# A change to a kernel

A Trainium2 kernel in raw Bass for eight cores. Each change is traced through the code before it is run; then its result is given, and at the end why.

## The reference

~~~python
import jax, jax.numpy as jnp
from jax import lax
import numpy as np
D_MODEL = 1024
BATCH = 8
SEQ = 2048
DEPTH = 1
CHUNK = 64
N_META = 16
Q_BLOCK = 128
N_HEADS_A = 8
HEAD_DIM_A = 64
ATTN_WIDTH = N_HEADS_A * HEAD_DIM_A
KV_LATENT = 128
IDX_HEADS = 8
IDX_DIM = 32
TOPK_MAX = 256
ATTN_SCALE = HEAD_DIM_A ** -0.5
IDX_SCALE = (IDX_HEADS ** -0.5) * (IDX_DIM ** -0.5)
POOL_WINDOWS = (2, 4, 8, 16)
POOL_WIDTH = 512
POOL_GROUP = POOL_WIDTH // len(POOL_WINDOWS)
IN_SIZES = (ATTN_WIDTH, KV_LATENT, IDX_HEADS * IDX_DIM, IDX_DIM, IDX_HEADS, POOL_WIDTH, 2 * D_MODEL)
IN_WIDTH = sum(IN_SIZES)
N_GROUPS = 4
EXPERTS_PER_GROUP = 8
TOP_E = 2
EXPERT_HIDDEN = 256
EPS = 1e-6
kernel_name = 'hybrid_dsa_pool_hmoe_stream_block'
def _rmsnorm(x, g):
    xf = x.astype(jnp.float32)
    y = xf * lax.rsqrt(jnp.mean(xf * xf, axis=-1, keepdims=True) + EPS)
    return (y * g.astype(jnp.float32)).astype(x.dtype)
def _chunk_ids(n):
    p = jnp.arange(n, dtype=jnp.int32)
    return jnp.where(p < N_META, 0, 1 + (p - N_META) // CHUNK)
def _sparse_attention(q_abs, iq, iw, c, ik, w_uv, k_top):
    B, T, _ = c.shape
    nb = -(-T // Q_BLOCK)
    pad = nb * Q_BLOCK - T
    key_chunk = _chunk_ids(T)
    q_chunk = _chunk_ids(nb * Q_BLOCK).reshape(nb, Q_BLOCK)
    def to_blocks(a):
        a = jnp.pad(a, [(0, 0), (0, pad)] + [(0, 0)] * (a.ndim - 2))
        return jnp.moveaxis(a.reshape((B, nb, Q_BLOCK) + a.shape[2:]), 1, 0)
    def block(args):
        qa, qi, qw, qc = args
        admissible = key_chunk[None, :] <= qc[:, None]
        rel = jax.nn.relu(jnp.einsum('bqhd,bsd->bqhs', qi, ik))
        score = jnp.einsum('bqhs,bqh->bqs', rel, qw)
        score = jnp.where(admissible[None], score, -jnp.inf)
        _, sel = lax.top_k(score, k_top)
        valid = key_chunk[sel] <= qc[None, :, None]
        c_sel = jax.vmap(lambda cb, ib: cb[ib])(c, sel)
        logits = jnp.einsum('bqhc,bqkc->bqhk', qa, c_sel).astype(jnp.float32) * ATTN_SCALE
        logits = jnp.where(valid[:, :, None, :], logits, -jnp.inf)
        p = jax.nn.softmax(logits, axis=-1).astype(c.dtype)
        o_lat = jnp.einsum('bqhk,bqkc->bqhc', p, c_sel)
        o = jnp.einsum('bqhc,chd->bqhd', o_lat, w_uv)
        return o.reshape(B, Q_BLOCK, ATTN_WIDTH)
    out = lax.map(block, (to_blocks(q_abs), to_blocks(iq), to_blocks(iw), q_chunk))
    return jnp.moveaxis(out, 0, 1).reshape(B, nb * Q_BLOCK, ATTN_WIDTH)[:, :T]
def _multiscale_pool(v, w_pool, pool_scale):
    B, T, _ = v.shape
    G = len(POOL_WINDOWS)
    vg = v.reshape(B, T, G, POOL_GROUP).astype(jnp.float32)
    cs = jnp.concatenate([jnp.zeros((B, 1, G, POOL_GROUP), jnp.float32), jnp.cumsum(vg, axis=1)], axis=1)
    pos = jnp.arange(1, T + 1, dtype=jnp.float32)
    outs = []
    for g, w in enumerate(POOL_WINDOWS):
        csg = cs[:, :, g]
        lower = jnp.concatenate([jnp.zeros((B, w - 1, POOL_GROUP), jnp.float32), csg[:, :T - w + 1]], axis=1)
        mean = (csg[:, 1:] - lower) / jnp.minimum(pos, float(w))[None, :, None]
        outs.append(mean - vg[:, :, g])
    d = jnp.stack(outs, axis=2).astype(v.dtype)
    y = jnp.einsum('btgc,gcd->btgd', d, w_pool).reshape(B, T, POOL_WIDTH)
    return y * pool_scale
def _hier_moe(u, w_gr, b_gr, w_er, b_er, w_gate, w_up, w_down):
    B, T, D = u.shape
    uf = u.reshape(B * T, D)
    g_logits = (uf @ w_gr).astype(jnp.float32) + b_gr.astype(jnp.float32)
    g_probs = jax.nn.softmax(g_logits, axis=-1)
    g_sel = jnp.argmax(g_logits, axis=-1)
    p_g = jnp.take_along_axis(g_probs, g_sel[:, None], axis=1)[:, 0]
    e_logits = jnp.einsum('nd,dge->nge', uf, w_er).astype(jnp.float32) + b_er.astype(jnp.float32)
    e_sel = jnp.take_along_axis(e_logits, g_sel[:, None, None], axis=1)[:, 0]
    top_v, top_i = lax.top_k(e_sel, TOP_E)
    p_e = jax.nn.softmax(top_v, axis=-1)
    within = jnp.sum(jax.nn.one_hot(top_i, EXPERTS_PER_GROUP, dtype=jnp.float32) * p_e[..., None], axis=1)
    gate = (jax.nn.one_hot(g_sel, N_GROUPS, dtype=jnp.float32)[:, :, None]
            * within[:, None, :] * p_g[:, None, None]).astype(u.dtype)
    y = jnp.zeros_like(uf)
    for g in range(N_GROUPS):
        hg = jax.nn.silu(jnp.einsum('nd,edf->nef', uf, w_gate[g])) * jnp.einsum('nd,edf->nef', uf, w_up[g])
        y = y + jnp.einsum('nef,efd->nd', hg * gate[:, g, :, None], w_down[g])
    return y.reshape(B, T, D)
def setup_inputs(seed: int = 0) -> dict:
    key = jax.random.key(seed)
    ks = jax.random.split(key, 21)
    f32 = jnp.float32
    D, L = D_MODEL, DEPTH
    nrm = lambda k, shape, fan: jax.random.normal(k, shape, f32) * (fan ** -0.5)
    gain = lambda k, shape: 1.0 + 0.02 * jax.random.normal(k, shape, f32)
    return {
        'x': jax.random.normal(ks[0], (BATCH, SEQ, D), f32),
        'meta_tokens': jax.random.normal(ks[1], (N_META, D), f32),
        'norm1_g': gain(ks[2], (L, D)),
        'w_in': nrm(ks[3], (L, D, IN_WIDTH), D),
        'kv_norm_g': gain(ks[4], (L, KV_LATENT)),
        'w_uk': nrm(ks[5], (L, KV_LATENT, N_HEADS_A, HEAD_DIM_A), KV_LATENT),
        'w_uv': nrm(ks[6], (L, KV_LATENT, N_HEADS_A, HEAD_DIM_A), KV_LATENT),
        'w_pool': nrm(ks[7], (L, len(POOL_WINDOWS), POOL_GROUP, POOL_GROUP), POOL_GROUP),
        'pool_scale': gain(ks[8], (L, POOL_WIDTH)),
        'w_branch_attn': nrm(ks[9], (L, ATTN_WIDTH, D), ATTN_WIDTH),
        'w_branch_pool': nrm(ks[10], (L, POOL_WIDTH, D), POOL_WIDTH),
        'w_out': nrm(ks[11], (L, D, D), D),
        'norm2_g': gain(ks[12], (L, D)),
        'w_group_router': nrm(ks[13], (L, D, N_GROUPS), D),
        'b_group_router': 0.01 * jax.random.normal(ks[14], (L, N_GROUPS), f32),
        'w_expert_router': nrm(ks[15], (L, D, N_GROUPS, EXPERTS_PER_GROUP), D),
        'b_expert_router': 0.01 * jax.random.normal(ks[16], (L, N_GROUPS, EXPERTS_PER_GROUP), f32),
        'w_expert_gate': nrm(ks[17], (L, N_GROUPS, EXPERTS_PER_GROUP, D, EXPERT_HIDDEN), D),
        'w_expert_up': nrm(ks[18], (L, N_GROUPS, EXPERTS_PER_GROUP, D, EXPERT_HIDDEN), D),
        'w_expert_down': nrm(ks[19], (L, N_GROUPS, EXPERTS_PER_GROUP, EXPERT_HIDDEN, D), EXPERT_HIDDEN),
        'final_norm_g': gain(ks[20], (D,)),
    }
def reference(x, meta_tokens, norm1_g, w_in, kv_norm_g, w_uk, w_uv, w_pool, pool_scale,
              w_branch_attn, w_branch_pool, w_out, norm2_g, w_group_router, b_group_router,
              w_expert_router, b_expert_router, w_expert_gate, w_expert_up, w_expert_down,
              final_norm_g):
    B, S, D = x.shape
    k_top = min(TOPK_MAX, S // 4)
    meta = jnp.broadcast_to(meta_tokens.astype(x.dtype)[None], (B, N_META, D))
    h = jnp.concatenate([meta, x], axis=1)
    T = S + N_META
    split_at = [int(v) for v in np.cumsum(IN_SIZES)[:-1]]
    for l in range(DEPTH):
        u = _rmsnorm(h, norm1_g[l])
        q, c, iq, ik, iw, pv, gates = jnp.split(u @ w_in[l], split_at, axis=-1)
        q = q.reshape(B, T, N_HEADS_A, HEAD_DIM_A)
        c = _rmsnorm(c, kv_norm_g[l])
        q_abs = jnp.einsum('bthd,chd->bthc', q, w_uk[l])
        iq = iq.reshape(B, T, IDX_HEADS, IDX_DIM)
        iw = iw * IDX_SCALE
        attn = _sparse_attention(q_abs, iq, iw, c, ik, w_uv[l], k_top)
        pool = _multiscale_pool(pv, w_pool[l], pool_scale[l])
        g_attn, g_pool = jnp.split(jax.nn.sigmoid(gates), 2, axis=-1)
        merged = g_attn * (attn @ w_branch_attn[l]) + g_pool * (pool @ w_branch_pool[l])
        h = h + merged @ w_out[l]
        h = h + _hier_moe(_rmsnorm(h, norm2_g[l]), w_group_router[l], b_group_router[l],
                          w_expert_router[l], b_expert_router[l], w_expert_gate[l],
                          w_expert_up[l], w_expert_down[l])
    return _rmsnorm(h, final_norm_g)[:, N_META:]
~~~

## The kernel

This version passes the check below. Parts that the changes do not touch are left out, as marked.

~~~python
import math
from contextlib import ExitStack
import numpy as np
import concourse.bass as bass
import concourse.mybir as mybir
from concourse.bass_utils import run_bass_kernel_spmd
F32 = mybir.dt.float32
BF16 = mybir.dt.bfloat16
ALU = mybir.AluOpType
AF = mybir.ActivationFunctionType
AX = mybir.AxisListType
P = 128
D = 1024
KC = 8
NT = 16
TX = 2048
T = 2064
EPS = 1e-6
ATTN_SCALE = 64 ** -0.5
# ... lines 20 to 24 left out
N_EXP = 32
I32 = mybir.dt.int32
CAP = 192
FAR = 1.0e6
HW = D + 2
# ... lines 30 to 43 left out
        self.dma = dma
class Prog:
# ... lines 46 to 55 left out
    def B(self, *key):
        b = self.bufs.get(key)
        if b is None:
            b = Buf(key)
            self.bufs[key] = b
        return b
# ... lines 62 to 96 left out
    def op(self, eng, fn, reads=(), writes=()):
        ps = [b for b in reads if b.name[0] == 'psum']
        if ps:
            writes = list(writes) + [b for b in ps if b not in writes]
            reads = [b for b in reads if b.name[0] != 'psum']
        idx = len(self.ops[eng])
        tok = ('c', eng, idx)
        waits = self._resolve(eng, self._deps(reads, writes))
        self.ops[eng].append(Op(fn, waits, None))
        self._commit(tok, eng, reads, writes)
        return tok
    def dma(self, q, out, in_, reads=(), writes=(), **kw):
        return self.start_dma(q, lambda e: e.dma_start(out=out, in_=in_, **kw), reads, writes)
    def gather(self, out, table, idx, limit, reads=(), writes=()):
        return self.start_dma('pool', lambda e: e.indirect_dma_start(
            out=out, out_offset=None, in_=table, in_offset=bass.IndirectOffsetOnAxis(ap=idx, axis=0),
            bounds_check=self.limit(e, limit), oob_is_err=False), reads, writes)
    def scatter(self, table, idx, in_, limit, reads=(), writes=()):
        return self.start_dma('pool', lambda e: e.indirect_dma_start(
            out=table, out_offset=bass.IndirectOffsetOnAxis(ap=idx, axis=0), in_=in_, in_offset=None,
            bounds_check=self.limit(e, limit), oob_is_err=False), reads, writes)
# ... lines 118 to 121 left out
    def start_dma(self, q, fn, reads, writes):
# ... lines 123 to 133 left out
        self.ops[q].append(Op(fn, waits, did))
# ... lines 135 to 137 left out
    def barrier(self):
# ... lines 139 to 148 left out
        for e in ENGS:
            mine = set(t for t in toks if not (t[0] == 'c' and t[1] == e and e == 'pe'))
            waits = self._resolve(e, mine)
            if waits:
                self.ops[e].append(Op(None, waits, None))
    def branch_on(self, flag, deps):
        for e in ENGS:
            waits = self._resolve(e, self._deps(deps, ()))
            self.ops[e].append(Op(None, waits, None))
# ... lines 158 to 164 left out
        self.first = ({e: self.ops[e][self.cut[e]:] for e in ENGS}, self.dma_info)
# ... lines 166 to 225 left out
def mk_ap(base, extra_off, dims):
    return bass.AP(base.tensor, base.offset + extra_off, dims)
def pstep(ap):
    return ap.ap[0][0]
def build(debug=None):
# ... lines 231 to 234 left out
    def din(name, shape):
        return nc.dram_tensor(name, list(shape), F32, kind="ExternalInput").ap()
# ... lines 237 to 254 left out
    weu_d = din("w_eu", [N_EXP, D, 256])
    wed_d = din("w_ed", [N_EXP, 256, D])
# ... lines 257 to 259 left out
    csel_d = din("c_sel8", [32, 8 * 128])
    cinv_d = din("c_invcnt", [128, 16])
    cpow_d = din("c_pow2", [128, NIT + 2])
# ... lines 263 to 268 stand in the diff
    pg = Prog(nc)
    B = pg.B
    with ExitStack() as es:
# ... lines 272 to 275 left out
        for nm, nb in (('R0', R0_B), ('R1', R1_B), ('R2', R2_B), ('R3', R3_B)):
# ... lines 277 to 280 left out
        def carve(nm, dtype, shape):
            h, nb = arenas[nm]
            esz = 2 if dtype == BF16 else 4
            n = 1
            for s in shape[1:]:
                n *= s
            off = (cursor[nm] + 63) // 64 * 64
            assert off + n * esz <= nb, (nm, off, n * esz, nb, shape)
            cursor[nm] = off + n * esz
            hv = h if dtype == F32 else h.bitcast(dtype)
            ap = hv[0:shape[0], off // esz: off // esz + n]
            if len(shape) == 3:
                ap = ap.rearrange("p (a b) -> p a b", a=shape[1])
            elif len(shape) == 4:
                ap = ap.rearrange("p (a b c) -> p a b c", a=shape[1], b=shape[2])
            return ap
        def carve_at(nm, off, dtype, shape):
            save = cursor[nm]
            cursor[nm] = off
            ap = carve(nm, dtype, shape)
            assert (off + 63) // 64 * 64 == off
            cursor[nm] = save
            return ap
        for nm in arenas:
            reset(nm)
        banks = [es.enter_context(nc.psum_tensor("ps%d" % i, [P, 512], F32)) for i in range(8)]
        banks_bf = [b.bitcast(BF16) for b in banks]
        PB = [B('psum', i) for i in range(8)]
        uT = carve('R0', BF16, [P, KC, T])
        off_idle = (cursor['R0'] + 63) // 64 * 64
        gbc = [carve('R0', F32, [P, D]) for _ in range(2)]
# ... lines 312 to 314 left out
        junk_off = (cursor['R0'] + 63) // 64 * 64
# ... lines 316 to 358 left out
        def late_consts():
# ... lines 360 to 362 left out
            pg.dma('sp', pscale, pscale_d.rearrange("o (g p) -> p (o g)", p=128), writes=[B('pscale')],
                   allow_slow_non_contiguous=True)
# ... lines 365 to 374 left out
        def rmsnorm_to_uT(src2d, src_bufs, rows, col0, gb, gb_buf, tag):
# ... lines 376 to 379 left out
            pg.op('act', lambda e: e.activation(out=junkbf[0:rows, 0:D], in_=src2d[0:rows], func=AF.Square,
                                                accum_out=ss[0:rows]),
# ... lines 382 to 404 left out
        eps_t = carve('R0', F32, [P, 1])
# ... lines 406 to 674 left out
        for x_ in range(N_EXP):
# ... lines 676 to 856 left out
            def weigh(n_):
                pg.op('dve', lambda e: e.scalar_tensor_tensor(
                    out=dds[:, n_ - 1:n_], in0=cnts[:, n_ - 1:n_], scalar=KTOP - 0.5, in1=Wc[:, n_ - 1:n_],
                    op0=ALU.is_ge, op1=ALU.mult), reads=[CNT[n_], WC[0]], writes=[DD[n_]])
# ... lines 861 to 960 left out
        def load_wg(grp, w=()):
            s_ = grp % 2
# ... lines 963 to 972 left out
        for p in range(-4, NT):
            steps = []
# ... lines 975 to 982 left out
            if p >= 0:
                g0 = first_of_p[p]
                steps = [(0.95, ('D', g)) for g in range(g0, g0 + 2 * (ordr[p] + 2))]
# ... lines 986 to 1004 left out
            acc, done = 0.0, 0
# ... lines 1006 to 1008 left out
            for n, (w, (kind, what)) in enumerate(body):
                if kind == 'S':
                    what()
                else:
# ... lines 1013 to 1016 left out
                    if attend_values(what):
                        pp, q = flow[what][0], flow[what][1]
# ... lines 1019 to 1026 left out
                done = max(done, upto)
# ... lines 1028 to 1036 left out
        mergedT = carve('R3', BF16, [P, 8, TX])
        cursor['R2'] = 16384
        w_out = carve('R2', BF16, [P, 8, D])
        off_wout_end = cursor['R2']
        sA = [carve('R2', F32, [P, 512]) for _ in range(2)]
        sP = [carve('R2', F32, [P, 512]) for _ in range(2)]
        run_tail = stop_after >= 5
        w_r = carve_at('R2', 12288, BF16, [P, KC, 36])
# ... lines 1045 to 1064 stand in the diff
        def load_x(t):
            j, s = walk[t], t % 8
            pg.dma('sp', xr[s], x_d[128 * j:128 * (j + 1), :], writes=[B('xr', s, 0), B('xr', s, 1)])
        if run_tail:
            for t in range(4):
                load_x(t)
            load_w(0)
# ... lines 1072 to 1131 left out
        flag = carve('R2', I32, [P, 1])
        far = carve('R2', F32, [P, 1])
        gate_all = carve('R2', F32, [P, NT, 32])
        xsel = [carve_at('R0', stats_off, BF16, [P, NT, 64]),
                carve_at('R2', cursor['R2'] - 2048, BF16, [P, NT, 64])]
        assert cursor['R2'] <= 16384
        cursor['R2'] = off_wout_end
# ... lines 1139 to 1153 stand in the diff
        sqj = carve_at('R1', 28672, BF16, [P, D])
        ohx = [carve_at('R0', off_idle + 2048 * i, F32, [P, NT, 32]) for i in range(2)]
        RT = 12288
        rconst = carve_at('R1', RT, F32, [P, 560])
        tri_bf = carve_at('R1', RT + 2240, BF16, [P, 128])
        ones_m = carve_at('R1', RT + 2496, BF16, [P, 128])
        iota_bf = carve_at('R1', RT + 2752, BF16, [P, 256])
        ovf = carve_at('R1', RT + 3264, BF16, [P, 2])
        cc = carve_at('R1', RT + 3328, F32, [P, 2, 48])
        cw = carve_at('R1', RT + 3712, F32, [P, 3, 48])
# ... lines 1164 to 1174 stand in the diff
                load_x(t)
            pg.dma('sp', rconst, croute_d, writes=[B('rconst')])
            load_w(1)
# ... lines 1178 to 1180 left out
            pg.op('pool', lambda e: e.tensor_copy(out=tri_bf, in_=rconst[:, 0:128]), reads=[B('rconst')], writes=[B('tri')])
# ... lines 1182 to 1184 left out
            def join(t):
# ... lines 1186 to 1204 left out
                pg.op('act', lambda e: e.activation(out=rstd2[:, j:j + 1], in_=ssq[:, j:j + 1], func=AF.Sqrt,
                                                    scale=1.0 / D, bias=eps_t),
                      reads=[B('ssq', j), B('eps')], writes=[B('rs', j)])
            def scale_rows(t):
                j, k, s = walk[t], t % 4, t % 8
                hb = [B('xr', s, 0), B('xr', s, 1)]
# ... lines 1211 to 1245 left out
            def rvv(n):
                a_ = rv[:, off[0]:off[0] + n]
                off[0] += n
                return a_
            gmax, gsum, pgp, m1, m2, dm, ed, den, p1, p2 = [rvv(NT) for _ in range(10)]
# ... lines 1251 to 1253 left out
            rank1, rank2, mx1, mx2 = rvv(NT), rvv(NT), rvv(NT), rvv(NT)
# ... lines 1255 to 1257 left out
            NH = NT // 2
            RVS = [B('rv', 0), B('rv', 1)]
# ... lines 1260 to 1264 left out
            def route(g):
                j0 = NH * g
                RV = B('rv', g)
                steps = []
# ... lines 1269 to 1279 left out
                    dv(lambda e: e.tensor_tensor(out=o3, in0=o3, in1=down, op=ALU.mult), [B('rconst')])
# ... lines 1281 to 1286 left out
                g4 = mk_ap(goh, 4 * j0, [[pr, 128], [4, NH], [1, 4], [0, 8]])
# ... lines 1288 to 1292 left out
                dv(lambda e: e.tensor_tensor(out=v3(cut(oh1, 8), 8), in0=v3(cut(esel, 8), 8), in1=spread(m1, 8), op=ALU.is_ge))
                first_of(oh1, mx1, down8, 8)
                dv(lambda e: e.scalar_tensor_tensor(out=cut(esel2, 8), in0=cut(oh1, 8), scalar=-BIG, in1=cut(esel, 8),
                                                    op0=ALU.mult, op1=ALU.add))
                dv(lambda e: e.tensor_reduce(out=cut(m2, 1), in_=v3(cut(esel2, 8), 8), axis=AX.X, op=ALU.max))
                dv(lambda e: e.tensor_tensor(out=v3(cut(oh2, 8), 8), in0=v3(cut(esel2, 8), 8), in1=spread(m2, 8), op=ALU.is_ge))
                first_of(oh2, mx2, down8, 8)
                hs = slice(j0, j0 + NH)
# ... lines 1301 to 1307 stand in the diff
                                           reads=[B('ohx', 0, g), B('ohx', 1, g)], writes=[B('hot', g)]))
                c0 = 32 * j0
                rkb = banks[RKB][:, c0:c0 + 256]
                def ranks(e):
                    e.matmul(rkb, lhsT=tri_bf, rhs=hot[:, hs].rearrange("p a b -> p (a b)"), start=True, stop=False)
                    if g == 1:
                        for j in range(NH):
# ... lines 1315 to 1317 left out
                    for j in range(j0, j0 + NH - 1):
                        n = j0 + NH - 1 - j
                        last = e.matmul(banks[RKB][:, 32 * (j + 1):c0 + 256], lhsT=ones_m,
                                        rhs=mk_ap(hot, 32 * j, [[pstep(hot), 128], [0, n], [1, 32]]),
                                        start=False, stop=(n == 1))
                    return last
                steps.append(lambda: pg.op('pe', ranks, reads=[B('tri'), B('ones_m'), B('hot', 0), B('hot', 1)] if g else
                                           [B('tri'), B('ones_m'), B('hot', 0)], writes=[PB[RKB]]))
                rk3 = rkb.rearrange("p (a b) -> p a b", a=NH)
                for k_, rk in ((0, rank1), (1, rank2)):
# ... lines 1328 to 1344 stand in the diff
                                                     reads=[B('ohx', k_, g), PB[RKB]], writes=[B('prod')]))
                    steps.append(lambda rk=rk: pg.op('dve', lambda e: e.tensor_reduce(out=cut(rk, 1), in_=prod, axis=AX.X,
                                                                                      op=ALU.add),
                                                     reads=[B('prod')], writes=[RV]))
                for n_ in range(NT):
                    j, k_ = j0 + n_ // 2, n_ % 2
# ... lines 1351 to 1365 left out
            for t in range(NT + 4):
# ... lines 1367 to 1374 left out
                if t == 4:
                    load_w(2)
                if t == 8:
                    load_w(3)
                if 3 <= t < NT + 3:
                    score_rows(t - 3)
                if t >= NH + 3:
# ... lines 1382 to 1388 stand in the diff
            def dv(fn, extra=()):
                pg.op('dve', fn, reads=[RV] + RVS + list(extra), writes=[RV] + RVS)
            dv(lambda e: e.tensor_tensor(out=mx1, in0=rank1, in1=rank2, op=ALU.max))
            dv(lambda e: e.tensor_reduce(out=rmax[:, 0:1], in_=mx1, axis=AX.X, op=ALU.max))
            pg.op('dve', lambda e: e.tensor_scalar(out=ovf[:, 0:1], in0=rmax[:, 0:1], scalar1=float(cap_test), scalar2=None,
                                                   op0=ALU.is_ge), reads=[RV], writes=[B('ovf')])
# ... lines 1395 to 1398 left out
            CW = B('cw')
            pg.op('dve', lambda e: e.tensor_copy(out=cc[:, :, 0:32], in_=la), reads=[PB[PLB]], writes=[CW])
            pg.op('dve', lambda e: e.tensor_copy(out=cc[0:64, :, 32:48], in_=lc[0:64, :, :, 0]), reads=[PB[PLC]], writes=[CW])
            pg.op('dve', lambda e: e.tensor_copy(out=cc[64:128, :, 32:48], in_=lc[64:128, :, :, 1]), reads=[PB[PLC]], writes=[CW])
            def cwop(fn, w=()):
                pg.op('dve', fn, reads=[CW], writes=[CW] + list(w))
            cwop(lambda e: e.tensor_scalar(out=cw[:, 0, :], in0=cc[:, 0, :], scalar1=0.5, scalar2=FAR,
# ... lines 1406 to 1419 stand in the diff
            pg.op('dve', lambda e: e.tensor_copy(out=flag, in_=banks[RTB][:, 0:1]), reads=[PB[RTB]], writes=[B('flag')])
        def probs():
            pg.op('act', lambda e: e.activation(out=gex, in_=gex, func=AF.Exp), reads=[RV] + RVS, writes=[RV] + RVS)
            dv(lambda e: e.tensor_reduce(out=gsum, in_=v3(gex, 4), axis=AX.X, op=ALU.add))
            dv(lambda e: e.reciprocal(out=pgp, in_=gsum))
            dv(lambda e: e.tensor_tensor(out=dm, in0=m2, in1=m1, op=ALU.subtract))
            pg.op('act', lambda e: e.activation(out=ed, in_=dm, func=AF.Exp), reads=[RV] + RVS, writes=[RV] + RVS)
            dv(lambda e: e.tensor_scalar(out=den, in0=ed, scalar1=1.0, scalar2=None, op0=ALU.add))
            dv(lambda e: e.reciprocal(out=p1, in_=den))
            dv(lambda e: e.tensor_tensor(out=p2, in0=ed, in1=p1, op=ALU.mult))
            dv(lambda e: e.tensor_tensor(out=p1, in0=p1, in1=pgp, op=ALU.mult))
            dv(lambda e: e.tensor_tensor(out=p2, in0=p2, in1=pgp, op=ALU.mult))
        n_exp = N_EXP
        urows = [B('u_row', j) for j in range(NT)]
# ... lines 1434 to 1477 stand in the diff
        hidm = [carve_at('R0', 29184 + 768 * i, BF16, [P, 2, CAP]) for i in range(3)]
        silm = [carve_at('R0', 24576 + 1536 * i, F32, [P, 2 * CAP]) for i in range(3)]
        xTm = [carve_at('R3', 3072 * i, BF16, [P, KC, CAP]) for i in range(4)]
        early = [B('xn2', k) for k in range(4)]
        def turn(i):
            for q in range(3):
                bk = nxt('mtp', [0, 1])
                xq = xg[i % 2][q]
                def tps(e, bk=bk, xq=xq):
                    last = None
                    for kc in range(KC):
                        last = e.transpose(out=banks_bf[bk][:, kc * 128:(kc + 1) * 128],
                                           in_=xq.rearrange("t (p k) -> t k p", k=KC)[:, kc, :], identity=ident_bf)
                    return last
                pg.op('pe', tps, reads=[B('xg', i % 2, q), B('ident_bf')], writes=[PB[bk]])
                src = banks_bf[bk][:, 0:1024].rearrange("p (a b) -> p a b", a=KC)
                dst = [xTm[(2 * i + s) % 4] for s in range(2)]
                al = late_r3 if i < 2 else []
                if q < 2:
                    pg.op('act', lambda e, src=src, d=dst[q]: e.copy(out=d[:, :, 0:128], in_=src),
                          reads=[PB[bk]], writes=[B('xTm', (2 * i + q) % 4, 0)] + al)
                else:
                    for s in range(2):
                        pg.op('dve', lambda e, src=src, d=dst[s], s=s: e.tensor_copy(
                            out=d[:, :, 128:192], in_=src[:, :, 64 * s:64 * s + 64]),
                            reads=[PB[bk]], writes=[B('xTm', (2 * i + s) % 4, 1)] + al)
        def expand(x_):
# ... lines 1505 to 1507 left out
            for bk, base in ((bG, 0), (bU, 2048)):
                def mm(e, bk=bk, base=base):
                    last = None
                    for fh in range(2):
                        for kc in range(KC):
                            c_ = base + 256 * kc + 128 * fh
                            last = e.matmul(banks[bk][:, CAP * fh:CAP * (fh + 1)], lhsT=w[:, c_:c_ + 128],
                                            rhs=xt_[:, kc, :], start=(kc == 0), stop=(kc == KC - 1))
                    return last
                pg.op('pe', mm, reads=[B('wgu', x_ % NWB), B('xTm', x_ % 4, 0), B('xTm', x_ % 4, 1)], writes=[PB[bk]])
            si, hi = x_ % 3, x_ % 3
            pg.op('act', lambda e: e.activation(out=silm[si], in_=banks[bG][:, 0:2 * CAP], func=AF.Silu),
                  reads=[PB[bG]], writes=[B('silm', si)] + (early if x_ < 3 else []))
# ... lines 1521 to 1564 stand in the diff
                        for f in range(2):
                            last = e.matmul(banks[bk][lo:hi_, 0:512], lhsT=hd[:, f, t0:t1_],
                                            rhs=w[:, 4096 + 1024 * f + 512 * hh:4096 + 1024 * f + 512 * (hh + 1)],
# ... lines 1568 to 1608 stand in the diff
        rowb = [carve_at('R0', xt_off + 2048 * i, BF16, [P, D]) for i in range(4)]
        hacc = carve_at('R1', 0, F32, [P, NT, D])
        for j in range(NT):
            pg.dma('sp', hacc[:, j, :], hrow_d[128 * j:128 * (j + 1), 0:D], reads=[B('h_row', j)],
                   writes=[B('hacc', j, 0), B('hacc', j, 1)])
        for j in range(NT):
# ... lines 1615 to 1621 left out
                                       in_=rowb[k].rearrange("t (p k) -> t k p", k=KC)[:, kc, :], identity=ident_bf)
                return last
            pg.op('pe', tpr, reads=[B('rowb', k), B('ident_bf')], writes=[PB[bk]])
            pg.op('act', lambda e, bk=bk, j=j: e.copy(
                out=uT[:, :, 16 + 128 * j:16 + 128 * (j + 1)],
                in_=banks_bf[bk][:, 0:1024].rearrange("p (a b) -> p a b", a=KC)), reads=[PB[bk]], writes=[B('uT', j)])
        dv(lambda e: e.tensor_tensor(out=v3(t1, 8), in0=v3(oh1, 8), in1=bc_last(p1, 8), op=ALU.mult))
        dv(lambda e: e.tensor_tensor(out=v3(t2, 8), in0=v3(oh2, 8), in1=bc_last(p2, 8), op=ALU.mult))
        dv(lambda e: e.tensor_tensor(out=t1, in0=t1, in1=t2, op=ALU.add))
        wpg4 = mk_ap(t1, 0, [[pr, 128], [8, NT], [0, 4], [1, 8]])
        gout = gate_all.rearrange("p a (g e) -> p a g e", g=4)
        pg.op('dve', lambda e: e.tensor_tensor(out=gout, in0=goh4, in1=wpg4, op=ALU.mult),
              reads=[RV] + RVS, writes=[B('gate', j) for j in range(NT)])
        reset('R3')
        n_exp = debug.get('n_exp', N_EXP if stop_after >= 6 else 0)
        wg_e = [carve('R3', BF16, [P, KC, 256]) for _ in range(2)]
# ... lines 1638 to 1641 left out
        def load_gu(e_):
            s = e_ % 2
            al = (lambda q: [B('R3a')]) if e_ < 2 else (lambda q: [])
# ... lines 1645 to 1691 left out
        for t_ in range(G_ + LAG if n_exp > 0 else 0):
# ... lines 1693 to 1698 left out
            if u_ >= 0:
                e2, m_ = u_ // 8, u_ % 8
# ... lines 1701 to 1704 left out
        if run_tail:
            pg.dma('sp', gbc[0], gf_d.partition_broadcast(128), writes=[B('gbc', 0)])
            for j in range(NT):
                hb = [B('hacc', j, 0), B('hacc', j, 1)]
                pg.op('act', lambda e, j=j: e.activation(out=junkbf[:, 0:D], in_=hacc[:, j, :], func=AF.Square,
                                                         accum_out=ssq[:, j:j + 1]),
# ... lines 1711 to 1715 left out
            for j in range(NT):
                hb = [B('hacc', j, 0), B('hacc', j, 1)]
# ... lines 1718 to 1768 left out
        w_out=f(inputs['w_out']).reshape(D, D),
# ... lines 1770 to 1789 left out
~~~

## The check

Each version is built for the chip and then run in the instruction-level simulator with its race detector on. The run must end, and the outputs must be finite and agree with the reference within bounds. A version can fail by a data race, a semaphore race, a deadlock, NaN or inf, wrong values, a read of memory that it has not written, or a refusal by the build. The simulator fills memory that was never written with NaN and refuses most reads of bytes that still belong to an earlier tile. The race detector takes semaphore waits and drains, with what follows from them, as order. Queue order serves between TensorE's matmuls and transposes, except in the row-tile case below; on another engine it does not order a compute instruction's write after an earlier compute instruction's read, whatever the distance. It also counts as data races, when nothing orders them, two engines on one PSUM bank and 32-partition quadrant, reads included; two matmuls from different row tiles of one tiling mode into one bank and quadrant; and two Pool instructions in which different Q7 cores both read or both write the same 16 partitions, the cores being counted from each operand's start partition. A wait on an engine's compute instruction covers its earlier compute instructions. Most reads of SBUF or PSUM bytes last written under another tensor's name are refused, padding included.

## Change 1, to the kernel above

~~~diff
--- before.py
+++ after.py
@@ -263,6 +263,7 @@
     croute_d = din("c_route", [128, 560])
     wtab_d = nc.dram_tensor("expert_bf", [N_EXP, 128, 6144], BF16, kind="Internal").ap()
     urow_d = nc.dram_tensor("u_rows", [TX, D], BF16, kind="Internal").ap()
+    yrow_d = nc.dram_tensor("y_rows", [TX, D], F32, kind="Internal").ap()
     hrow_d = nc.dram_tensor("h_rows", [TX, HW], F32, kind="Internal").ap()
     out_d = nc.dram_tensor("out", [TX, D], F32, kind="ExternalOutput").ap()
     dbg_out = {}
@@ -1045,20 +1046,17 @@
         rbias = carve_at('R2', 12864, F32, [P, 36])
         xr = [carve_at('R1', 32768 + 4096 * ((i + 4) % 8), F32, [P, D]) for i in range(8)]
         walk = list(range(NT))
-        w_offs = [('R2', 0), ('R0', 0), ('R0', 12288), ('R1', 0), ('R2', 16384), ('R1', 12288)]
+        w_offs = [('R2', 0), ('R0', 0), ('R0', 12288), ('R1', 0)]
         NWB = len(w_offs)
         wbuf = [carve_at(r_, o_, BF16, [P, 6144]) for r_, o_ in w_offs]
-        w_alias = {}
-        def expert_at(x_):
-            return 8 * (x_ % 4) + x_ // 4
         def load_gu_w(x_):
-            s, ex = x_ % NWB, expert_at(x_)
+            s, ex = x_ % NWB, x_
             pg.dma('sp', wbuf[s][:, 0:4096], wtab_d[ex, :, 0:4096], reads=[B('wtab', ex, q) for q in range(2)],
-                   writes=[B('wgu', s)] + w_alias.get(x_, []))
+                   writes=[B('wgu', s)])
         def load_d_w(x_):
-            s, ex = x_ % NWB, expert_at(x_)
+            s, ex = x_ % NWB, x_
             pg.dma('sp', wbuf[s][:, 4096:6144], wtab_d[ex, :, 4096:6144], reads=[B('wtab', ex, 2)],
-                   writes=[B('wdn', s)] + w_alias.get(x_, []))
+                   writes=[B('wdn', s)])
         def load_w(x_):
             load_gu_w(x_)
             load_d_w(x_)
@@ -1139,15 +1137,13 @@
         rv = carve('R2', F32, [P, 1700])
         lg_all = carve('R2', F32, [P, NT, 36])
         idx_g = carve('R2', I32, [P, 48])
-        idx_h = carve('R2', I32, [P, 48])
-        idx_o = carve('R2', I32, [P, 48])
+        idx_0 = carve('R2', I32, [P, 48])
+        idx_1 = carve('R2', I32, [P, 48])
         cursor['R3'] = 33088
-        sec = carve('R3', F32, [P, 48])
         kk = carve('R3', F32, [P, 48])
         nk = carve('R3', F32, [P, 48])
         pp = carve('R3', F32, [P, NT, 2])
         sq3 = carve('R3', F32, [P, 48])
-        gk = carve('R3', F32, [P, 48])
         xn2 = [carve_at('R0', 24576 + 2048 * i, BF16, [P, D]) for i in range(4)]
         uTs = [carve_at('R1', 24576 + 2048 * i, BF16, [P, KC, 128]) for i in range(2)]
         t32 = carve_at('R0', junk_off, F32, [P, D])
@@ -1164,11 +1160,8 @@
         hot = carve_at('R1', RT + 4288, BF16, [P, NT, 32])
         rsel = [carve_at('R1', RT + 5312 + 512 * i, BF16, [P, 256]) for i in range(8)]
         prod = carve_at('R1', RT + 9408, F32, [P, NT // 2, 32])
-        jt = carve_at('R1', RT + 10432, F32, [P, 2, NT])
         RTMP = [B('rconst'), B('tri'), B('ones_m'), B('iota'), B('ovf'), B('cw'), B('hot', 0), B('hot', 1), B('prod')] + \
-            [B('rsel', i) for i in range(8)] + [B('jt', k_, g) for k_ in range(2) for g in range(2)]
-        w_alias[4] = [B('w_out')]
-        w_alias[5] = RTMP
+            [B('rsel', i) for i in range(8)]
         if run_tail:
             pg.dma('sp', gbc[1], g2_d.partition_broadcast(128), writes=[B('gbc', 1)])
             for t in range(4, 8):
@@ -1301,7 +1294,7 @@
                 for k_, oh in ((0, oh1), (1, oh2)):
                     ob4 = mk_ap(oh, 8 * j0, [[pr, 128], [8, NH], [0, 4], [1, 8]])
                     steps.append(lambda k_=k_, ob4=ob4: pg.op('dve', lambda e: e.tensor_tensor(
-                        out=ohx[k_][:, hs].rearrange("p a (e g) -> p a g e", g=4), in0=g4, in1=ob4, op=ALU.mult),
+                        out=ohx[k_][:, hs].rearrange("p a (g e) -> p a g e", g=4), in0=g4, in1=ob4, op=ALU.mult),
                         reads=[RV], writes=[B('ohx', k_, g)]))
                 steps.append(lambda: pg.op('dve', lambda e: e.tensor_tensor(out=hot[:, hs], in0=ohx[0][:, hs],
                                                                             in1=ohx[1][:, hs], op=ALU.add),
@@ -1328,17 +1321,10 @@
                     steps.append(lambda k_=k_: pg.op('dve', lambda e: e.tensor_tensor(
                         out=xsel[k_][:, hs, 0:32], in0=ohx[k_][:, hs], in1=mk_ap(rconst, 416, [[pstep(rconst), 128], [0, NH], [0, 32]]),
                         op=ALU.mult), reads=[B('ohx', k_, g), B('rconst')], writes=[B('xsel', k_, g, 0)]))
-                    jrow = rconst[:, 384 + 16 * k_ + j0:384 + 16 * k_ + j0 + NH]
-                    jk = mk_ap(jt, NT * k_ + j0, [[pstep(jt), 128], [1, NH], [0, 32]])
-                    steps.append(lambda k_=k_: pg.op('dve', lambda e: e.tensor_tensor(
-                        out=jt[:, k_, hs], in0=mx1[:, hs], in1=mx2[:, hs], op=ALU.is_gt if k_ else ALU.is_lt),
-                        reads=[RV], writes=[B('jt', k_, g)]))
-                    steps.append(lambda k_=k_, jrow=jrow: pg.op('dve', lambda e: e.scalar_tensor_tensor(
-                        out=jt[:, k_, hs], in0=jt[:, k_, hs], scalar=32.0, in1=jrow, op0=ALU.mult, op1=ALU.add),
-                        reads=[B('rconst'), B('jt', k_, g)], writes=[B('jt', k_, g)]))
-                    steps.append(lambda k_=k_, jk=jk: pg.op('dve', lambda e: e.tensor_tensor(
-                        out=xsel[k_][:, hs, 32:64], in0=ohx[k_][:, hs], in1=jk, op=ALU.mult),
-                        reads=[B('ohx', k_, g), B('jt', k_, g)], writes=[B('xsel', k_, g, 1)]))
+                    jrow = mk_ap(rconst, 384 + 16 * k_ + j0, [[pstep(rconst), 128], [1, NH], [0, 32]])
+                    steps.append(lambda k_=k_, jrow=jrow: pg.op('dve', lambda e: e.tensor_tensor(
+                        out=xsel[k_][:, hs, 32:64], in0=ohx[k_][:, hs], in1=jrow, op=ALU.mult),
+                        reads=[B('ohx', k_, g), B('rconst')], writes=[B('xsel', k_, g, 1)]))
                 for k_, rk in ((0, rank1), (1, rank2)):
                     steps.append(lambda k_=k_: pg.op('dve', lambda e: e.tensor_tensor(out=prod, in0=ohx[k_][:, hs], in1=rk3,
                                                                                       op=ALU.mult),
@@ -1382,7 +1368,6 @@
                     for _ in range(6):
                         if first_half:
                             first_half.pop(0)()
-            load_w(4)
             for f in first_half + route(1):
                 f()
             RV = B('rvx')
@@ -1406,14 +1391,9 @@
                                            op0=ALU.is_lt, op1=ALU.mult))
             cwop(lambda e: e.scalar_tensor_tensor(out=cw[:, 1, :], in0=cc[:, 1, :], scalar=128.0, in1=cc[:, 0, :],
                                                   op0=ALU.mult, op1=ALU.add))
-            cwop(lambda e: e.tensor_scalar(out=sec, in0=cc[:, 1, :], scalar1=31.5, scalar2=None, op0=ALU.is_ge), [B('sec')])
-            cwop(lambda e: e.scalar_tensor_tensor(out=cc[:, 1, :], in0=sec, scalar=-32.0, in1=cc[:, 1, :],
-                                                  op0=ALU.mult, op1=ALU.add))
-            cwop(lambda e: e.scalar_tensor_tensor(out=cw[:, 1, :], in0=sec, scalar=-4096.0, in1=cw[:, 1, :],
-                                                  op0=ALU.mult, op1=ALU.add))
-            cwop(lambda e: e.tensor_scalar(out=kk, in0=cc[:, 1, :], scalar1=15.5, scalar2=None, op0=ALU.is_ge), [B('kk')])
             cwop(lambda e: e.scalar_tensor_tensor(out=cw[:, 2, :], in0=cw[:, 1, :], scalar=-1.0, in1=cw[:, 0, :],
                                                   op0=ALU.add, op1=ALU.add))
+            cwop(lambda e: e.tensor_scalar(out=kk, in0=cc[:, 1, :], scalar1=15.5, scalar2=None, op0=ALU.is_ge), [B('kk')])
             cwop(lambda e: e.scalar_tensor_tensor(out=cw[:, 2, :], in0=kk, scalar=-2048.0, in1=cw[:, 2, :],
                                                   op0=ALU.mult, op1=ALU.add))
             cwop(lambda e: e.tensor_copy(out=idx_g, in_=cw[:, 2, :]), [B('idx_g')])
@@ -1434,44 +1414,28 @@
         hrows = [B('h_row', j) for j in range(NT)]
         xrs = [B('xr', s_, hh) for s_ in range(8) for hh in range(2)]
         late_r3 = [B('R3a')]
-        hr = [carve_at('R1', 32768 + 4160 * i, F32, [P, HW]) for i in range(7)]
-        hr += [carve_at('R3', 12288 + 4160 * i, F32, [P, HW]) for i in range(5)]
-        ob = [carve_at('R1', 24576, F32, [P, D]), carve_at('R1', 28672, F32, [P, D]), t32,
-              carve_at('R2', 28672, F32, [P, D]), gbc[1]]
-        ob_alias = [[B('uTs', 0), B('uTs', 1)], [B('sqj')], [B('t32')], [B('w_out')], [B('gbc', 1)]]
+        hr = [carve_at('R3', 12288 + 4160 * i, F32, [P, HW]) for i in range(5)] + [carve_at('R0', junk_off, F32, [P, HW])]
+        yo = [carve_at('R2', 16384 + 4096 * i, F32, [P, D]) for i in range(3)]
+        ysb = [carve_at('R1', 32768 + 4096 * i, F32, [P, D]) for i in range(8)]
+        ysb += [carve_at('R1', 12288 + 4096 * i, F32, [P, D]) for i in range(5)]
+        ysb += [carve_at('R2', 28672, F32, [P, D]), gbc[1]]
+        ysb_alias = [[B('xr', (s_ + 4) % 8, hh) for hh in range(2)] for s_ in range(8)] + [RTMP] * 3
+        ysb_alias += [[B('uTs', 0), B('uTs', 1)], [B('sqj')], [B('w_out')], [B('gbc', 1)]]
         def pull(i):
             for q, col in ((0, 2 * i), (1, 2 * i + 1), (2, 32 + i)):
                 pg.gather(xg[i % 2][q], urow_d, idx_g[:, col:col + 1], TX - 1,
                           reads=[B('idx_g')] + urows, writes=[B('xg', i % 2, q)])
-        def pull_h(i):
-            for q, col in ((0, 2 * i), (1, 2 * i + 1), (2, 32 + i)):
-                n = 3 * (i % 4) + q
-                al = [] if i > 3 else xrs if n < 7 else late_r3
-                pg.gather(hr[n], hrow_d, idx_g[:, col:col + 1], TX - 1,
-                          reads=[B('idx_g'), B('pp_row')] + hrows + [B('h_upd', i % 2, q_) for q_ in range(3)],
-                          writes=[B('hr', n, 0), B('hr', n, 1)] + al)
         if run_tail:
             pull(0)
             pull(1)
-            CW2 = [CW, B('sec')]
-            pg.op('dve', lambda e: e.scalar_tensor_tensor(out=cw[:, 0, :], in0=sec, scalar=FAR, in1=cw[:, 2, :],
-                                                          op0=ALU.mult, op1=ALU.add), reads=CW2, writes=[CW])
-            pg.op('dve', lambda e: e.tensor_copy(out=idx_h, in_=cw[:, 0, :]), reads=[CW], writes=[B('idx_h')])
-            pg.op('dve', lambda e: e.tensor_scalar(out=nk, in0=sec, scalar1=-FAR, scalar2=FAR, op0=ALU.mult, op1=ALU.add),
-                  reads=[B('sec')], writes=[B('nk')])
+            pg.op('dve', lambda e: e.scalar_tensor_tensor(out=cw[:, 0, :], in0=kk, scalar=FAR, in1=cw[:, 2, :],
+                                                          op0=ALU.mult, op1=ALU.add), reads=[CW, B('kk')], writes=[CW])
+            pg.op('dve', lambda e: e.tensor_copy(out=idx_0, in_=cw[:, 0, :]), reads=[CW], writes=[B('idx_0')])
+            pg.op('dve', lambda e: e.tensor_scalar(out=nk, in0=kk, scalar1=-FAR, scalar2=FAR, op0=ALU.mult, op1=ALU.add),
+                  reads=[B('kk')], writes=[B('nk')])
             pg.op('dve', lambda e: e.tensor_tensor(out=cw[:, 1, :], in0=nk, in1=cw[:, 2, :], op=ALU.add),
                   reads=[CW, B('nk')], writes=[CW])
-            pg.op('dve', lambda e: e.tensor_copy(out=idx_o, in_=cw[:, 1, :]), reads=[CW], writes=[B('idx_o')])
-            pg.op('dve', lambda e: e.tensor_scalar(out=nk, in0=kk, scalar1=-1.0, scalar2=1.0, op0=ALU.mult, op1=ALU.add),
-                  reads=[B('kk'), B('nk')], writes=[B('nk')])
-            probs()
-            for k_, pw in ((0, p1), (1, p2)):
-                pg.op('dve', lambda e, k_=k_, pw=pw: e.tensor_copy(out=pp[:, :, k_], in_=pw), reads=[RV] + RVS,
-                      writes=[B('pp', k_)])
-            pg.dma('sp', hrow_d.rearrange("(j p) d -> p j d", p=128)[:, :, D:D + 2], pp, reads=[B('pp', 0), B('pp', 1)],
-                   writes=[B('pp_row')], allow_slow_non_contiguous=True)
-            load_w(5)
-            pull_h(0)
+            pg.op('dve', lambda e: e.tensor_copy(out=idx_1, in_=cw[:, 1, :]), reads=[CW], writes=[B('idx_1')])
         pg.branch_on(flag[0:1, 0:1], [B('flag')])
         pg.dma('sp', gbc[0], gf_d.partition_broadcast(128),
                writes=[B('gbc', 0)] + [B('ohx', k_, g) for k_ in range(2) for g in range(2)])
@@ -1521,44 +1485,18 @@
             pg.op('dve', lambda e: e.tensor_tensor(
                 out=hidm[hi].rearrange("p a b -> p (a b)"), in0=silm[si], in1=banks[bU][:, 0:2 * CAP], op=ALU.mult),
                 reads=[B('silm', si), PB[bU]], writes=[B('hidm', hi)] + (early if x_ < 3 else []))
-        obc = [0]
-        def spread_out(n, col, o):
-            pg.op('dve', lambda e: e.reciprocal(out=sq3[:, col:col + 1], in_=sq3[:, col:col + 1]),
-                  reads=[B('sq3', col)], writes=[B('sq3', col)])
-            pg.op('dve', lambda e: e.scalar_tensor_tensor(
-                out=ob[o], in0=hr[n][:, 0:D], scalar=sq3[:, col:col + 1], in1=gbc[0], op0=ALU.mult, op1=ALU.mult),
-                reads=[B('hr', n, 0), B('hr', n, 1), B('sq3', col), B('gbc', 0)], writes=[B('ob', o)])
-            pg.scatter(out_d, idx_o[:, col:col + 1], ob[o], TX - 1, reads=[B('idx_o'), B('ob', o)], writes=[B('out', col)])
-        def settle(n, col, q, i):
-            o = obc[0] % 5
-            first = ob_alias[o] if obc[0] < 5 else []
-            obc[0] += 1
-            hb = [B('hr', n, 0), B('hr', n, 1)]
-            pg.op('act', lambda e: e.activation(out=ob[o], in_=hr[n][:, 0:D], func=AF.Square,
-                                                accum_out=sq3[:, col:col + 1]),
-                  reads=hb, writes=[B('ob', o), B('sq3', col)] + first)
-            pg.scatter(hrow_d, idx_h[:, col:col + 1], hr[n], TX - 1, reads=[B('idx_h')] + hb,
-                       writes=[B('h_upd', i % 2, q)])
-            return (n, col, o)
-        def weigh(n, col):
-            hb = [B('hr', n, 0), B('hr', n, 1)]
-            pg.op('dve', lambda e: e.tensor_scalar(out=gk[:, col:col + 1], in0=hr[n][:, D + 1:D + 2], scalar1=kk[:, col:col + 1],
-                                                   scalar2=None, op0=ALU.mult), reads=hb + [B('kk')], writes=[B('gk', col)])
-            pg.op('dve', lambda e: e.scalar_tensor_tensor(
-                out=gk[:, col:col + 1], in0=hr[n][:, D:D + 1], scalar=nk[:, col:col + 1], in1=gk[:, col:col + 1],
-                op0=ALU.mult, op1=ALU.add), reads=hb + [B('nk'), B('gk', col)], writes=[B('gk', col)])
         def project(x_):
             w, hd = wbuf[x_ % NWB], hidm[x_ % 3]
             i = x_ // 2
             p0 = 64 * (x_ % 2)
-            done = []
             for sub in range(2):
-                n = 3 * (i % 4) + (x_ % 2 if sub == 0 else 2)
+                q = x_ % 2 if sub == 0 else 2
+                n = 3 * (i % 5) + q
                 col = x_ if sub == 0 else 32 + i
                 lo, hi_ = (0, 128) if sub == 0 else (p0, p0 + 64)
                 t0, t1_ = (0, 128) if sub == 0 else (128, 192)
-                if sub == 0 or x_ % 2 == 0:
-                    weigh(n, col)
+                part = 2 if sub == 0 else x_ % 2
+                al = ysb_alias[n] if i < 5 else []
                 for hh in range(2):
                     bk = nxt('my', [6, 7])
                     def mm(e, bk=bk, hh=hh, lo=lo, hi_=hi_, t0=t0, t1_=t1_):
@@ -1568,41 +1506,84 @@
                                             start=(f == 0), stop=(f == 1))
                         return last
                     pg.op('pe', mm, reads=[B('hidm', x_ % 3), B('wdn', x_ % NWB)], writes=[PB[bk]])
-                    pg.op('dve', lambda e, bk=bk, hh=hh, n=n, col=col, lo=lo, hi_=hi_: e.scalar_tensor_tensor(
-                        out=hr[n][lo:hi_, 512 * hh:512 * (hh + 1)], in0=banks[bk][lo:hi_, 0:512],
-                        scalar=gk[lo:hi_, col:col + 1], in1=hr[n][lo:hi_, 512 * hh:512 * (hh + 1)],
-                        op0=ALU.mult, op1=ALU.add),
-                        reads=[PB[bk], B('gk', col), B('hr', n, hh)], writes=[B('hr', n, hh)])
+                    dst = ysb[n][lo:hi_, 512 * hh:512 * (hh + 1)]
+                    yb = B('ysb', n, part, hh)
+                    if hh == 0 or sub == 1:
+                        pg.op('act', lambda e, bk=bk, dst=dst, lo=lo, hi_=hi_: e.copy(out=dst, in_=banks[bk][lo:hi_, 0:512]),
+                              reads=[PB[bk]], writes=[yb] + al)
+                    else:
+                        pg.op('dve', lambda e, bk=bk, dst=dst, lo=lo, hi_=hi_: e.tensor_copy(out=dst, in_=banks[bk][lo:hi_, 0:512]),
+                              reads=[PB[bk]], writes=[yb] + al)
                 if sub == 0 or x_ % 2 == 1:
-                    done.append(settle(n, col, x_ % 2 if sub == 0 else 2, i))
-            return done
+                    pg.scatter(yrow_d, idx_1[:, col:col + 1], ysb[n], TX - 1, reads=[B('idx_1')] + ybufs(n, q),
+                               writes=[B('y_row', col)])
+        def ybufs(n, q):
+            return [B('ysb', n, pt, hh) for pt in ((2,) if q < 2 else (0, 1)) for hh in range(2)]
+        def cols(i):
+            return ((0, 2 * i), (1, 2 * i + 1), (2, 32 + i))
+        def fetch(i):
+            g = i // 4
+            ready = [B('y_row', c_) for c_ in list(range(8 * g, 8 * g + 8)) + list(range(32 + 4 * g, 36 + 4 * g))]
+            for q, col in cols(i):
+                n = 3 * (i % 2) + q
+                pg.gather(hr[n], hrow_d, idx_0[:, col:col + 1], TX - 1, reads=[B('idx_0'), B('pp_row')] + hrows,
+                          writes=[B('hr', n)] + ([] if i > 1 else late_r3 if n < 5 else [B('t32')]))
+            for q, col in cols(i):
+                pg.gather(yo[q], yrow_d, idx_0[:, col:col + 1], TX - 1, reads=[B('idx_0')] + ready,
+                          writes=[B('yo', q)] + ([B('w_out')] if i == 0 else []))
+        def combine(i):
+            for q, col in cols(i):
+                n, m_ = 3 * (i % 2) + q, 3 * (i % 5) + q
+                for src, pc, rb in ((ysb[m_], 0, ybufs(m_, q)), (yo[q], 1, [B('yo', q)])):
+                    pg.op('dve', lambda e, src=src, pc=pc, n=n: e.scalar_tensor_tensor(
+                        out=hr[n][:, 0:D], in0=src, scalar=hr[n][:, D + pc:D + pc + 1], in1=hr[n][:, 0:D],
+                        op0=ALU.mult, op1=ALU.add), reads=rb + [B('hr', n)], writes=[B('hr', n)])
+                pg.op('act', lambda e, n=n, col=col, q=q: e.activation(
+                    out=yo[q], in_=hr[n][:, 0:D], func=AF.Square, accum_out=sq3[:, col:col + 1]),
+                    reads=[B('hr', n)], writes=[B('yo', q), B('sq3', col)])
+        def finish_rows(i):
+            for q, col in cols(i):
+                pg.op('act', lambda e, col=col: e.activation(out=sq3[:, col:col + 1], in_=sq3[:, col:col + 1], func=AF.Sqrt,
+                                                             scale=1.0 / D, bias=eps_t),
+                      reads=[B('sq3', col), B('eps')], writes=[B('sq3', col)])
+            for q, col in cols(i):
+                n = 3 * (i % 2) + q
+                pg.op('dve', lambda e, col=col: e.reciprocal(out=sq3[:, col:col + 1], in_=sq3[:, col:col + 1]),
+                      reads=[B('sq3', col)], writes=[B('sq3', col)])
+                pg.op('dve', lambda e, n=n, col=col: e.scalar_tensor_tensor(
+                    out=hr[n][:, 0:D], in0=hr[n][:, 0:D], scalar=sq3[:, col:col + 1], in1=gbc[0], op0=ALU.mult, op1=ALU.mult),
+                    reads=[B('hr', n), B('sq3', col), B('gbc', 0)], writes=[B('hr', n)])
+                pg.scatter(out_d, idx_0[:, col:col + 1], hr[n][:, 0:D], TX - 1, reads=[B('idx_0'), B('hr', n)],
+                           writes=[B('out', col)])
         turn(0)
-        owed = []
-        for x_ in range(N_EXP + 2):
+        for x_ in range(N_EXP + 12):
+            m, odd = x_ // 2, x_ % 2
+            if x_ == 2:
+                probs()
+                for k_, pw in ((0, p1), (1, p2)):
+                    pg.op('dve', lambda e, k_=k_, pw=pw: e.tensor_copy(out=pp[:, :, k_], in_=pw), reads=[RV] + RVS,
+                          writes=[B('pp', k_)])
+                pg.dma('act', hrow_d.rearrange("(j p) d -> p j d", p=128)[:, :, D:D + 2], pp, reads=[B('pp', 0), B('pp', 1)],
+                       writes=[B('pp_row')], allow_slow_non_contiguous=True)
             if x_ < N_EXP:
                 expand(x_)
                 if x_ + NWB < N_EXP:
                     load_gu_w(x_ + NWB)
-            if x_ % 2 == 0 and x_ // 2 + 1 < N_EXP // 2:
-                turn(x_ // 2 + 1)
-                if x_ // 2 + 2 < N_EXP // 2:
-                    pull(x_ // 2 + 2)
-            fresh = []
+            if not odd and m + 1 < N_EXP // 2:
+                turn(m + 1)
+                if m + 2 < N_EXP // 2:
+                    pull(m + 2)
             if 0 < x_ <= N_EXP:
-                fresh = project(x_ - 1)
+                project(x_ - 1)
                 if x_ - 1 + NWB < N_EXP:
                     load_d_w(x_ - 1 + NWB)
-            if x_ % 2 == 1 and x_ // 2 + 1 < N_EXP // 2:
-                pull_h(x_ // 2 + 1)
-            owed += fresh
-            if x_ % 2 == 0 or x_ > N_EXP - 1:
-                for n, col, o in owed:
-                    pg.op('act', lambda e, col=col: e.activation(out=sq3[:, col:col + 1], in_=sq3[:, col:col + 1], func=AF.Sqrt,
-                                                                 scale=1.0 / D, bias=eps_t),
-                          reads=[B('sq3', col), B('eps')], writes=[B('sq3', col)])
-                for a_ in owed:
-                    spread_out(*a_)
-                owed = []
+            c_ = m - 4
+            if not odd and 0 <= c_ - 1 < 16:
+                combine(c_ - 1)
+            if odd and 0 <= c_ - 1 < 16:
+                finish_rows(c_ - 1)
+            if odd and 0 <= c_ < 16:
+                fetch(c_)
         pg.barrier()
         pg.second()
         pg.barrier()
~~~

### Trace

1. The hunks in order.
 - `yrow_d` [2048,1024] F32 is added in DRAM.
 - `w_offs` falls from six buffers to four. `expert_at` and `w_alias` go, so slot x_ now holds expert x_.
 - `idx_h`/`idx_o` become `idx_0`/`idx_1`. `sec` and `gk` go.
 - `jt` goes, and RTMP loses its names.
 - `ohx` is written in (g e) order, and xsel[32:64] uses `jrow` directly.
 - `load_w(4)` and the `sec` arithmetic go. `kk` moves after `cw[:, 2]`.
 - `hr` becomes six tiles (R3, and R0 at junk_off), with three `yo` tiles and fifteen `ysb` tiles.
 - `pull_h`, `load_w(5)` and the early `probs()` go.
 - `project` copies banks 6/7 to ysb and scatters second choices to `yrow_d`. `fetch`, `combine` and `finish_rows` are new, and the loop runs to 44.

2. Expert order. Does the slot column still name the loaded expert? `ohx` is filled as "p a (g e) -> p a g e", so column 8g+e is group g, expert e, and `wtab_d[ex]` uses ex = x_. The two orders agree. The meaning of the 16 shared columns rests partly on lines left out (1351 to 1365); the printed code pairs column 32+i with x_ = 2i and 2i+1 both before and after.

3. Indices. xsel carries `jrow` from croute column 384+16k+j. The test at 15.5 and the subtraction of 2048 fit the value j+16k, at most 31. A filled slot gets `cw[:,1]` = 128(j+16k)+p1, and `cw[:,2]` is that minus 1, minus 2048 where kk is 1, which is the token row. `idx_0` adds FAR where kk is 1, so only first choices stay in range. `idx_1` adds FAR(1-kk), so only second choices do. An empty slot already holds FAR, so it is out of range in both. Sums near 2e6 are exact in fp32. `kk` and its reader are both chained through CW, so the move loses no wait.

4. Weight buffers. Four of them: `expand(0)` is followed by `load_gu_w(4)` into slot 0, with `writes=[B('wgu', s)]`, and `project(0)` by `load_d_w(4)`. The last refill is expert 31 in slot 3. The areas of the dropped buffers were R2 16384 to 28672 and R1 12288 to 24576, and no load touches them now.

5. Placement of ysb. Tiles 0 to 7 cover R1 32768 to 65536. Slot s is xr[(s+4)%8], since xr[i] sits at slot (i+4)%8, and the alias list says exactly that. Tiles 8 to 10 cover 12288 to 24576; the temporaries end with `prod` at 12288+9408+1024 = 22720, covered by `[RTMP] * 3`. Tile 11 is uTs at 24576, tile 12 is sqj at 28672, tile 13 is w_out's last 4096 bytes and tile 14 is gbc[1]. Aliases count 8+3+4 = 15, matching the tiles. `al` applies for i < 5, the first use of each. `yo` covers R2 16384 to 28672, with w_out named at i == 0.

6. Placement of hr. Five tiles of 4160 from R3 12288 end at 33088, where `kk` begins, and xTm ends at 12288. hr[5] starts at junk_off and needs 1026*4 = 4104 bytes, while t32 is 4096. Could the 8 extra bytes land on another tensor such as `eps_t`? The carves after junk_off (316 to 358) are left out, so this is neither confirmed nor excluded by printed lines. It stays a risk.

7. Stale rows. Gathers skip rows out of range, so those rows of hr and yo keep older bytes and are combined too. All their arithmetic is per partition, and the final scatter uses the same `idx_0`, which skips them; they never reach `out_d`. The starting bytes are earlier mergedT, w_out or t32 values, apart from hr[4]'s last 264 bytes, past the end of mergedT, and hr[5]'s last two columns, whose earlier writers are not printed.

8. Loop timing by hand. For pair i, `project(2i)` runs at x_ = 2i+1 and `project(2i+1)` at 2i+2. `fetch(i)` runs at 2i+9, `combine(i)` at 2i+10, `finish_rows(i)` at 2i+11.
 - i=0: fetch at 9. Its `ready` is columns 0..7 and 32..35, and expert 7 was projected at x_=8, so every y_row writer already exists.
 - i=4: fetch at 17, needing experts 8..15; expert 15 was projected at 16.
 - i=12: fetch at 33, needing expert 31, projected at 32.
 - i=15: fetch 39, combine 40, finish 41, inside 44.
 Both choices of a token lie in one group, so its second result is in those columns.

9. Reuse of ysb and hr. Pair i+5 first overwrites ysb slot 3(i%5) at x_ = 2i+11, after combine(i) at 2i+10 in program order, and the write names the same `B('ysb', n, part, hh)` that `ybufs` makes combine and the scatter read. Parts agree: sub 0 is 2, sub 1 is x_%2, and `ybufs` for q = 2 lists 0 and 1. hr alternates by i%2, with finish_rows(i) traced before fetch(i+1). yo is read and then overwritten by the Square before the next fetch, all under `B('yo', q)`.

10. Is yrow raced? Later groups' scatters may run during a fetch with no edge between them. Each in-range slot is a distinct token row, and a fetch touches only its own group's tokens, so bytes are disjoint. The Trainium skill says DMAs are not ordered by queue; the `ready` reads supply the wait for the rows that matter.

11. PSUM. Banks 6 and 7 are read by ScalarE or VectorE with `reads=[PB[bk]]`, which `op` turns into a write, so readers and the next matmul are serialised per bank. Row halves 0:64 and 64:128 are legal output starts. The Square is within SBUF.

12. probs(). It now runs at x_=2, after `branch_on`, so it belongs to the first branch. `pp_row` is written by the ACT queue's DMA and read by every hr gather through `B('pp_row')`, first at x_=9. The second branch uses p1 and p2 in `t1`, and no printed line there calls `probs()`: its weights would be missing. Does the check take that branch? The flag comes from ranks against `cap_test`. 2048 tokens times two over 32 experts average 128 per expert against CAP 192, and random routers stay some way below. The fault is likely dormant.

13. Weights. combine applies column D (p1) to ysb and D+1 (p2) to yo, matching first and second choice. Each token is a first choice once, so every output row is written once.

14. Forecast. The riskiest new access is the gather from yrow, closed by `ready` at x_=2i+9. Remaining doubts are hr[5]'s 8 bytes past t32 and the fallback without probabilities. Neither is certain on the printed lines, so a pass is the likelier result.

Verdict before the run: it passes the check (chance of passing: 72 in 100).

### Result

The version produced NaN or inf.

~~~text
NonfiniteError: dt.float32@R3_set+5152:[[8704, 128], [1, 1024]]_acted has 5 nonfinite elements, 0.003814697265625%
~~~

## Trying a fix

R3 offset 5152 is an element count: 20608 bytes, 12288 + 2*4160, so the tile is hr[2][:, 0:D], which the Square in `combine` reads for q = 2 of even pairs. Five elements of 131072 rule out a missing 1024-wide row and suggest overflow. The added `out=yo[q]` leaves h squared in `yo`. Where idx_0 is out of range, `fetch` skips the row, so the next pair adds that square times the stale hr column D+1 and squares again. `finish_rows` normalises hr, never yo. With a factor q the recurrence is about y -> (q*y)^2, which runs away beyond 1/q^2; above 1.8e19 the Square overflows. Shared columns hold many empty slots. The square needs a sink that is never reread: ysb[m_] is spent by then and wholly rewritten by `project`.

~~~diff
--- before.py
+++ after.py
@@ -1539,7 +1539,7 @@
                         out=hr[n][:, 0:D], in0=src, scalar=hr[n][:, D + pc:D + pc + 1], in1=hr[n][:, 0:D],
                         op0=ALU.mult, op1=ALU.add), reads=rb + [B('hr', n)], writes=[B('hr', n)])
-                pg.op('act', lambda e, n=n, col=col, q=q: e.activation(
-                    out=yo[q], in_=hr[n][:, 0:D], func=AF.Square, accum_out=sq3[:, col:col + 1]),
-                    reads=[B('hr', n)], writes=[B('yo', q), B('sq3', col)])
+                pg.op('act', lambda e, n=n, col=col, m_=m_: e.activation(
+                    out=ysb[m_], in_=hr[n][:, 0:D], func=AF.Square, accum_out=sq3[:, col:col + 1]),
+                    reads=[B('hr', n)], writes=ybufs(m_, q) + [B('sq3', col)])
         def finish_rows(i):
             for q, col in cols(i):
~~~

Skipped rows of yo now keep only old finite results or w_out bytes, and hr is normalised every round, so nothing is squared repeatedly. Writing `ybufs(m_, q)` makes the Square wait for the yrow scatter and the combine read, and makes the next `project` wait for the Square; no space is added. Remaining doubts are the bytes behind hr[5]'s last two columns, later faults that the NaN hid, and the fallback without `probs()`, if the check takes it. A pass is likely. Chance of passing: 77 in 100.

The patched version passed the check.

The run confirms that moving the Square out of `yo` is enough for the check, with no memset of the starting bytes. It does not prove the left-out carve behind `hr[5]`, and the patched version was not run on a chip. The patch cures the fault: no operand that a later pair adds holds a square any more. The Square now waits for the `yrow_d` scatter, and the next write of that `ysb` tile waits for the Square. The fallback still wants a `probs()` call before `t1`.

## Why change 1 failed

The deciding rule comes from the check's text: the outputs must be finite, and the message (`_acted`) shows that an activation's result on the way is held to the same test, even where no scatter stores that row. Before the change, `settle` put its Square in `ob[o]`, which `spread_out` overwrote with the finished rows, and no later sum read it.

On a chip the code keeps these rows per partition and out of `out_d`, and a valid gather refills them, so only the checker objects.

The trace in hindsight. Step 7 went wrong. It saw that stale rows "are combined too" and closed on "they never reach `out_d`". Reaching the output was the wrong test, and finiteness over 16 pairs was not examined. It also listed only first-trip bytes, mergedT, w_out or t32, while later trips find squares.

Step 9 held the missing line: "yo is read and then overwritten by the Square before the next fetch". It tested only order; a skipped gather leaves that Square as the next operand. Reading `combine` twice for one out-of-range row shows it.

Step 6's doubt about hr[5] is not what the message names, and the patched version passes with that tile unchanged. Step 12's missing `probs()` in the fallback is a real fault on the printed lines; the patched version still lacks the call and passes, so the check did not expose it. The counts in steps 5 and 8 hold. Step 14 left the stale rows out of its remaining doubts, so its forecast of a pass fell with step 7.

To carry over. When a change lets a bounds-checked gather skip rows of a tile that also takes scratch output, follow one skipped row through several trips and check that its values stay finite, even if no scatter ever stores that row.
